# Two-layer hybrid decoder: forgetting attention, retention and a gated feed-forward block

A Trainium2 kernel in Tile, and a series of changes to it. Each change is traced through the code, then its result is given.

The kernel keeps the hidden state as eight `[128, T]` tiles `h` and runs `DEPTH` = 2 layers of forgetting attention, retention heads, output projection and a gated feed-forward block. In the dense products each fp32 operand is split into a rounded high part and a remainder, and three matmuls (high-high, high-low, low-high) accumulate in PSUM. Work is cut into closures that `run` calls one after another, so that weight loads, splits, attention steps and dense matmuls interleave. Short-lived tiles come from tagged rings, such as the four slots of tag `"w"`, and from the phase pools `att` and `ffn`. The framework derives waits from the reads and writes of each tile, and a tile gets its slot at its first write.

## The inputs

The reference program's inputs, by name, type and shape:

~~~text
x: float32 [1, 512, 1024]
meta_tokens: float32 [16, 1024]
attn_norm: float32 [2, 1024]
w_in: float32 [2, 1024, 3592]
b_fgate: float32 [2, 8]
ret_gn: float32 [2, 512]
w_out: float32 [2, 1024, 1024]
ffn_norm: float32 [2, 1024]
w_gate: float32 [2, 1024, 2816]
w_up: float32 [2, 1024, 2816]
w_down: float32 [2, 2816, 1024]
final_norm: float32 [1024]
~~~

## The kernel

This version passes the check below. Parts that the changes do not touch are left out, as marked.

~~~python
import math
from contextlib import ExitStack
import numpy as np
import concourse.bass as bass
import concourse.tile as tile
from concourse import mybir
from concourse._compat import with_exitstack
F32 = mybir.dt.float32
F32R = mybir.dt.float32r
AF = mybir.ActivationFunctionType
ALU = mybir.AluOpType
D = 1024
NK = D // 128
SEQ = 512
META = 16
T = SEQ + META
DEPTH = 2
FH = 8
FP = FH // 2
RH = 4
DFF = 2816
NF = DFF // 128
ROUNDS = ((0, 3), (3, 7), (7, 11), (11, 15), (15, 19), (19, 22))
PLAIN = 3
HB = NK // 2
EPS = 1e-6
NBLK = SEQ // 128
PAD = 128 - META
TP = PAD + T
GAMMA = tuple(1.0 - 2.0 ** (-5 - h) for h in range(RH))
NEG = -1.0e30
HALF = T // 2
@with_exitstack
def hybrid_kernel(ctx, tc, x_t, w_in, w_fl, w_out, w_gate, w_up, w_down, w_last, g_fin, vecs, b_fg, rope, decay, mask, ident, out_t):
    nc = tc.nc
    const = ctx.enter_context(tc.tile_pool(name="const", bufs=1))
    state = ctx.enter_context(tc.tile_pool(name="state", bufs=1))
    wp = ctx.enter_context(tc.tile_pool(name="wp", bufs=2))
    tmp = ctx.enter_context(tc.tile_pool(name="tmp", bufs=2))
    psd = ctx.enter_context(tc.tile_pool(name="psd", bufs=2, space=bass.MemoryType.PSUM))
    psa = ctx.enter_context(tc.tile_pool(name="psa", bufs=4, space=bass.MemoryType.PSUM))
    h = [state.tile([128, T], F32, name=f"h{k}") for k in range(NK)]
    idt = const.tile([128, 128], F32, name="idt")
    nc.gpsimd.dma_start(idt, ident)
    msk = const.tile([128, 128], F32, name="msk")
    nc.gpsimd.dma_start(msk, mask)
    vec = const.tile([128, vecs.shape[1]], F32, name="vec")
    nc.scalar.dma_start(vec, vecs)
    bfg = const.tile([FH, DEPTH], F32, name="bfg")
    nc.gpsimd.dma_start(bfg, b_fg)
    ones = const.tile([128, 128], F32R, name="ones")
    nc.vector.memset(ones.bitcast(F32), 1.0)
    epsc = const.tile([128, 1], F32, name="epsc")
    nc.vector.memset(epsc, EPS)
    onec = const.tile([128, 1], F32, name="onec")
    nc.vector.memset(onec, 1.0)
    p_tiles, pm_tiles, vt_tiles, low_keys = [], [], [], []
    rot = {"p": 0, "pm": 0, "vt": 0}
    phase = {}
    def enter(name):
        if phase:
            phase["cm"].__exit__(None, None, None)
            phase.clear()
        if name:
            phase["cm"] = tc.tile_pool(name=name, bufs=1, reuse_waits="tile")
            phase[name] = phase["cm"].__enter__()
    def enter_att(l):
        enter("att")
        low_keys[:] = [phase["att"].tile([128, T], F32R, name=f"kl{s}") for s in range(2)]
        for s, t in enumerate(low_keys):
            (nc.gpsimd if l else nc.vector).memset(t[64 * (1 - s):64 * (2 - s)].bitcast(F32), 0.0)
        for lst, n, shape in ((p_tiles, 4, [128, TP]), (pm_tiles, 2, [META, 128]), (vt_tiles, 1, [128, TP])):
            lst[:] = [phase["att"].tile(shape, F32, name=f"pd{shape[1]}_{n}_{i}") for i in range(n)]
            for t in lst:
                (nc.gpsimd if l else nc.vector).memset(t[:, 0:PAD], 0.0)
    def take(lst, key):
        t = lst[rot[key] % len(lst)]
        rot[key] += 1
        return t
    def sv(t, real, p0=0, p1=128):
        if real:
            return t[p0:p1, META:T]
        return t[p0:p1, 0:T].rearrange("p (a b) -> p a b", a=2)
    def pv(ps, real, p0=0, p1=128):
        if real:
            return ps[p0:p1, 0, 0:SEQ]
        return ps[p0:p1, :, 0:HALF]
    def pieces(real):
        if real:
            return [(META, T)]
        return [(0, HALF), (HALF, T)]
    def vcol(c):
        return vec[:, c:c + 1]
    def split(hi, lo, src):
        nc.scalar.copy(hi, src)
        nc.vector.tensor_sub(lo, src, hi.bitcast(F32))
    jobs = []
    def fetch(j):
        job = jobs[j]
        if "load" in job:
            job["load"]()
        elif "raw" not in job:
            n = job["src"].shape[1]
            job["raw"] = wp.tile([128, NK, 128], F32, name="raw", tag="raw", bufs=3)
            for c0, c1 in (((0, 2), (2, NK)) if j == 0 else ((0, n),)):
                nc.sync.dma_start(job["raw"][:, c0:c1], job["src"][:, c0:c1])
    def wring(tag):
        pool = phase["ffn"] if tag[0] == "f" else wp
        return pool.tile([128, NK, 128], F32R, name=tag, tag=tag, bufs=2)
    def convert(j, upto=NK):
# ... lines 111 to 114 left out
        if "make" in job:
# ... lines 116 to 120 left out
            return
        n = job["src"].shape[1]
        if "w" not in job:
            job["w"] = [(NK, wp.tile([128, NK, 128], F32R, name="whi", tag="whi"),
                         wp.tile([128, NK, 128], F32R, name="wlo", tag="wlo"))]
            job["split"] = 0
        sub = nc.gpsimd.tensor_sub if job["pool"] else nc.vector.tensor_sub
        while job["split"] < min(n, upto):
            c0 = job["split"]
            c1 = min(n, 2 if j + c0 == 0 else c0 + 4)
            size, hi, lo = job["w"][c0 // job["w"][0][0]]
# ... lines 132 to 134 left out
            sub(lo, job["raw"][:, c0:c1], hi.bitcast(F32))
            job["split"] = c1
    def dense_steps(src, parts, pool=False, banks=False, ahead=(1, 4)):
        j = len(jobs)
        jobs.append({"src": src, "pool": pool})
        def chunk(k0, k, n, xs, cols, ps, done):
            def go():
                convert(j)
                if k == 0:
                    t = [psum_a() for _ in cols] if banks else psum()
                    ps.append(t)
                    ps.append(t if banks else [t[:, b] for b in range(2)])
                size = jobs[j]["w"][0][0]
                _, hi, lo = jobs[j]["w"][(k0 + k) // size]
                wk = (k0 + k) % size
                xh, xl = xs(k)
                for i, (w, x) in enumerate(((hi, xh), (hi, xl), (lo, xh))):
                    for b, (c0, c1) in enumerate(cols):
                        nc.tensor.matmul(ps[1][b][:, 0:c1 - c0], w[:, wk, :], x[:, c0:c1],
                                         start=(k == 0 and i == 0), stop=(k == n - 1 and i == 2))
                if k == n - 1:
                    done(ps[0])
                for half, at_step in enumerate(ahead):
                    if k0 + k == at_step:
                        convert(j + 1, 4 * half + 4)
            return go
        steps = []
        for k0, xs, n, cols, done in parts:
            ps = []
            steps += [chunk(k0, k, n, xs, cols, ps, done) for k in range(n)]
        return steps
    def run(steps):
        for f in steps:
            f()
    def spread(steps, a, b):
        d = (b - a) / max(len(steps) - 1, 1)
        return [(a + i * d, f) for i, f in enumerate(steps)]
    def merge(base, *placed):
        todo = sorted((p for group in placed for p in group), key=lambda p: p[0])
        out = []
        for i, f in enumerate(base):
            while todo and todo[0][0] <= i:
                out.append(todo.pop(0)[1])
            out.append(f)
        return out + [f for _, f in todo]
    def psum():
        return psd.tile([128, 2, 512], F32, name="psd", tag="psd")
    def psum_a():
        return psa.tile([128, 512], F32, name="psa", tag="psa")
    tags = {"tq": ("w", 4), "xsw": ("w", 4), "sq": ("w", 4), "sd": ("w", 4), "ol": ("w", 4), "z": ("w", 4),
            "z2": ("w", 4), "sqh": ("sqh", 1), "sql": ("sql", 1), "r": ("w", 4),
            "sg": ("sg", 1), "R": ("R", 1), "nwt": ("nwt", 1), "ss": ("nwt", 1)}
    def tt(name, dt=F32):
        tag, bufs = tags[name]
        return tmp.tile([128, T], dt, name=name, tag=tag, bufs=bufs)
    def at(tag, dt=F32R, shape=(128, T), bufs=None):
        return phase["att"].tile(list(shape), dt, name=tag, tag=tag, bufs=bufs)
    def fft(tag, dt=F32R, shape=(128, T), bufs=None):
        return phase["ffn"].tile(list(shape), dt, name=tag, tag=tag, bufs=bufs)
    def col_parts(src, cols):
        c_all = slice(cols[0][0], cols[-1][1])
        sh = tt("sqh", F32R)
        sl = tt("sql", F32R)
        split(sh[:, c_all], sl[:, c_all], src[:, c_all])
        return sh, sl
    def col_rstd(parts, n, cols, rname):
        c_all = slice(cols[0][0], cols[-1][1])
        views = [psum_a()[:, 0:c1 - c0] for c0, c1 in cols]
        for i, s in enumerate(parts):
            for v, (c0, c1) in zip(views, cols):
                nc.tensor.matmul(v, ones, s[:, c0:c1], start=(i == 0), stop=(i == len(parts) - 1))
        r = tt(rname)
        a = tt("nwt")
        for v, (c0, c1) in zip(views, cols):
            nc.scalar.activation(r[:, c0:c1], v, AF.Ln, bias=epsc, scale=1.0 / n)
        nc.scalar.activation(r[:, c_all], r[:, c_all], AF.Exp, scale=-0.5)
        nc.vector.tensor_mul(a[:, c_all], r[:, c_all], r[:, c_all])
        for v, (c0, c1) in zip(views, cols):
# ... lines 213 to 215 left out
    RSC = -1.0 / (2.0 * D)
    FULL = ((0, HALF), (HALF, T))
    REAL = ((META, T),)
    def scale_split(st, gcol, cols):
        c = slice(cols[0][0], cols[-1][1])
        st["x"] = []
        for k in range(NK):
            xh = state.tile([128, T], F32R, name=f"xh{k}", tag=f"xh{k}")
            xl = state.tile([128, T], F32R, name=f"xl{k}", tag=f"xl{k}")
            g = vcol(gcol + k)
            nc.scalar.activation(xh[:, c], h[k][:, c], AF.Copy, scale=g)
            nc.vector.scalar_tensor_tensor(xl[:, c], h[k][:, c], g, xh[:, c].bitcast(F32),
                                           ALU.mult, ALU.subtract)
            st["x"].append((xh, xl))
    def squares(st, cols):
        c = slice(cols[0][0], cols[-1][1])
        acc = tt("ss")
        for k in range(NK):
            if k == 0:
                nc.scalar.activation(acc[:, c], h[0][:, c], AF.Square)
            else:
                sq = tt("sq")
                nc.scalar.activation(sq[:, c], h[k][:, c], AF.Square)
                nc.vector.tensor_add(acc[:, c], acc[:, c], sq[:, c])
        st["parts"] = col_parts(acc, cols)
    def rstd(st, cols, rname="R"):
        st["R"] = col_rstd(st["parts"], D, cols, rname)
    def mix_tile(i):
        return at(f"mxh{i}"), at(f"mxl{i}")
    V_ATTN, V_FFN, V_GN = 0, 2 * NK, 4 * NK
    ROWS = ((0, 64), (64, 128))
    def forget_gates(l, st):
        wfr = wp.tile([128, NK, FH], F32, name="wfr", tag="wfr", bufs=1)
        nc.sync.dma_start(wfr, w_fl[l])
        wf = at("pth", shape=(128, NK, 128))
        nc.gpsimd.memset(wf.bitcast(F32), 0.0)
        split(wf[:, :, 0:FH], wf[:, :, 32:32 + FH], wfr)
        psf = [psum_a() for _ in FULL]
        for i in range(2 * NK):
            k, part = i // 2, i % 2
            for ps, (c0, c1) in zip(psf, FULL):
                nc.tensor.matmul(ps[:, 0:c1 - c0], wf[:, k, :], st["x"][k][part][:, c0:c1],
                                 start=(i == 0), stop=(i == 2 * NK - 1))
        z = tt("z")[0:FH]
# ... lines 260 to 264 left out
    def forget_sums(l, st):
        z = st["z"]
        z2 = tt("z2")[0:FH]
        nbfg = tmp.tile([FH, 1], F32, name="nbfg", tag="nbfg")
        nc.vector.tensor_scalar_mul(nbfg, bfg[:, l:l + 1], -1.0)
        nc.vector.scalar_tensor_tensor(z, z, RSC, st["R"][0:FH, :], ALU.mult, ALU.mult)
        nc.scalar.activation(z2, z, AF.Abs, bias=bfg[:, l:l + 1])
        nc.scalar.activation(z2, z2, AF.Exp, scale=-1.0)
        nc.scalar.activation(z2, z2, AF.Ln, bias=onec[0:FH])
        nc.scalar.activation(z, z, AF.Relu, scale=-1.0, bias=nbfg)
        nc.vector.tensor_add(z, z, z2)
        nc.vector.tensor_tensor_scan(z2, z, z, 0.0, ALU.add, ALU.max)
        st["cdr"] = tc.dram_tile([FH, T], F32, name=f"cdr{l}")
        nc.sync.dma_start(st["cdr"], z2)
    def silu(t, last=False):
        nc.scalar.activation(t, t, AF.Silu)
        if last:
            tc.keep_in_program_order(nc.scalar.preload_act_table_set("natural_log_exp_and_others"))
    def transpose_into(src, offs, parts=128, last=128):
        out = []
        for j0 in range(0, len(offs), 4):
            grp = offs[j0:j0 + 4]
            ps = psum_a()
            rows = last if j0 + len(grp) == len(offs) and len(grp) == 1 else 128
            for j, o in enumerate(grp):
                nc.tensor.transpose(ps[0:rows, 128 * j:128 * j + parts], src[:, o:o + rows], idt[0:parts, 0:parts])
            out.append((j0, len(grp), rows, ps[0:rows, 0:128 * len(grp)].rearrange("p (j q) -> p j q", j=len(grp))))
        return out
    def fox_dense(l, g, ly, real, st):
        QC = REAL if real else FULL
        def q_done(ps):
            tq = tt("tq")
            nc.vector.scalar_tensor_tensor(sv(tq, real), pv(ps, real), RSC / 8.0, sv(ly["R"], real), ALU.mult, ALU.mult)
            st["q"] = []
            for s in range(2):
                t = at(f"qs{s}")
                a0, a1 = ROWS[s]
                b0, b1 = ROWS[1 - s]
                nc.scalar.copy(sv(t, real, a0, a1), sv(tq, real, a0, a1))
                nc.vector.tensor_sub(sv(t, real, b0, b1), sv(tq, real, a0, a1), sv(t, real, a0, a1).bitcast(F32))
                st["q"].append(t)
        def k_done(ps):
            tk = tt("tq")
            nc.vector.scalar_tensor_tensor(sv(tk, False), pv(ps, False), RSC, sv(ly["R"], False), ALU.mult, ALU.mult)
            st["k"] = []
            for s in range(2):
                kh = at(f"kh{s}")
                kl = low_keys[s]
                a0, a1 = ROWS[s]
                for b0, b1 in (ROWS[s], ROWS[1 - s]):
                    nc.scalar.copy(kh[b0:b1, :], tk[a0:a1, :])
                nc.vector.tensor_sub(kl[a0:a1, :], tk[a0:a1, :], kh[a0:a1, :].bitcast(F32))
                st["k"].append((kh, kl))
        def v_done(ps):
            vt = take(vt_tiles, "vt")
            for t, (c0, c1) in zip(ps, FULL):
                nc.vector.scalar_tensor_tensor(vt[:, PAD + c0:PAD + c1], t[:, 0:c1 - c0], RSC, ly["R"][:, c0:c1],
                                               ALU.mult, ALU.mult)
            st["vt"] = vt
        first = l + g == 0
        return [dense_steps(w_in[l, 3 * g + i], [(0, lambda k: ly["x"][k], NK, c, f)], not first or i == 2, i == 2,
                            ((), (7, 7))[i] if first and i < 2 else (1, 4))
                for i, (c, f) in enumerate(((QC, q_done), (FULL, k_done), (FULL, v_done)))]
    def fox_steps(g, st, ly, real):
        blocks = list(range(0 if real else -1, NBLK))
        todo = [(s, b) for s in range(2) for b in blocks]
        info = {}
        def values():
            st["v"] = [at(f"vv{s}", shape=(128, 5, 128)) for s in range(2)]
            for j0, n, _, p3 in transpose_into(st["vt"], [128 * j for j in range(5)]):
                for s in range(2):
                    v = st["v"][s][:, j0:j0 + n]
                    a0, a1 = ROWS[s]
                    b0, b1 = ROWS[1 - s]
                    nc.scalar.copy(v[:, :, a0:a1], p3[:, :, a0:a1])
                    nc.vector.tensor_sub(v[:, :, b0:b1], p3[:, :, a0:a1], v[:, :, a0:a1].bitcast(F32))
            st["mt"] = at("mixt", F32)
        def span(b):
            nq = META if b < 0 else 128
            nk = META if b < 0 else META + 128 * (b + 1)
            return nq, nk, (0 if b < 0 else META + 128 * b)
        def scores(s, b):
            nq, nk, q0 = span(b)
            if b == blocks[0]:
                bc = at("bc", F32, bufs=2)
                hd = 2 * g + s
                nc.sync.dma_start(bc, ly["cdr"][hd:hd + 1, :].partition_broadcast(128))
                st["bc"] = bc
            bc = st["bc"]
            segs = FULL if nk == T else ((0, nk),)
            pt = take(pm_tiles, "pm") if b < 0 else take(p_tiles, "p")
            mins = []
            normalise()
            for c0, c1 in segs:
                sc = psum_a()
                for i, kk in enumerate(st["k"][s]):
                    nc.tensor.matmul(sc[0:nq, 0:c1 - c0], st["q"][s][:, q0:q0 + nq], kk[:, c0:c1],
                                     start=(i == 0), stop=(i == 1))
                if c1 == nk:
                    diag = sc[0:nq, c1 - c0 - nq:c1 - c0]
                    nc.vector.tensor_add(diag, diag, msk[0:nq, 0:nq])
                nm = tmp.tile([128, 1], F32, name="nmax", tag="nmax", bufs=6)
                nc.vector.tensor_tensor_reduce(pt[:, PAD + c0:PAD + c1], sc[0:nq, 0:c1 - c0], bc[0:nq, c0:c1],
                                               -1.0, 3.0e38, ALU.add, ALU.min, nm[0:nq])
                mins.append(nm)
            nmax = mins[0]
            if len(mins) > 1:
                nc.vector.tensor_tensor(nmax, mins[0], mins[1], ALU.min)
            if b < 0:
                rsum = tmp.tile([META, 1], F32, name="rsum", tag="rsum", bufs=4)
            else:
                if (s, b) == (0, 0):
                    st["sums"] = tmp.tile([128, NBLK, 2], F32, name="sums", tag="sums")
                rsum = st["sums"][:, b, s:s + 1]
            pr = pt[:, PAD:PAD + nk]
            nc.scalar.activation(pr, pr, AF.Exp, bias=nmax[0:nq], scale=-1.0, accum_out=rsum)
            info[s, b] = pt
            if b < 0:
                info["open"] = (pr, rsum)
            elif (s, b) == todo[-1]:
                nc.vector.reciprocal(st["sums"], st["sums"])
                st["rows"] = tt("tq")
                nc.scalar.copy(st["rows"][:, 0:SEQ].rearrange("p (b s d) -> p b s d", b=NBLK, s=2),
                               st["sums"].unsqueeze(3).broadcast_to([128, NBLK, 2, 64]))
        def normalise():
            if "open" in info:
                pr, rs = info.pop("open")
                nc.vector.reciprocal(rs, rs)
                nc.vector.tensor_scalar_mul(pr, pr, rs)
        def turn(s, b):
            nq, nk, q0 = span(b)
            if b == blocks[0]:
                st["pt"] = (at("pth", shape=(128, 5, T)), at("ptl", shape=(128, 5, T)))
            pth, ptl = st["pt"]
            if (s, b) == todo[-2]:
                normalise()
            for j0, n, _, p3 in transpose_into(info[s, b], [128 * j for j in range(b + 2)], nq):
                split(pth[:, j0:j0 + n, q0:q0 + nq], ptl[:, j0:j0 + n, q0:q0 + nq], p3[:, :, 0:nq])
        def product(s):
            mt, v, pt = st["mt"], st["v"][s], st["pt"]
            a0, a1 = ROWS[s]
            b0, b1 = ROWS[1 - s]
            ol = tt("ol")
            if not real:
                po = psum_a()
                for i, pp in enumerate(pt):
                    nc.tensor.matmul(po[:, 0:META], v[:, 0, :], pp[:, 0, 0:META], start=(i == 0), stop=(i == 1))
                nc.scalar.copy(ol[a0:a1, 0:META], po[b0:b1, 0:META])
                nc.vector.tensor_add(mt[a0:a1, 0:META], po[a0:a1, 0:META], ol[a0:a1, 0:META])
            po = psum_a()
            for j in range(5):
                c0 = max(0, 128 * (j - 1))
                for i, pp in enumerate(pt):
                    nc.tensor.matmul(po[:, c0:SEQ], v[:, j, :], pp[:, j, META + c0:T],
                                     start=(j == 0 and i == 0), stop=(j == 4 and i == 1))
            nc.scalar.copy(ol[a0:a1, META:T], po[b0:b1, :])
            nc.vector.tensor_add(mt[a0:a1, META:T], po[a0:a1, :], ol[a0:a1, META:T])
            if s == 1:
                rb = psum_a()
                for b in range(NBLK):
                    nc.tensor.transpose(rb[:, 128 * b:128 * b + 128], st["rows"][:, 128 * b:128 * b + 128], idt)
                nc.vector.tensor_mul(mt[:, META:T], rb, mt[:, META:T])
                mh, ml = mix_tile(2 * (g % 2))
                split(sv(mh, real), sv(ml, real), sv(mt, real))
                st["mix"] = (mh, ml)
        steps = []
        n = len(todo)
        lag = 3
        for i in range(n + lag):
# ... lines 434 to 437 left out
            if i >= lag:
                s, b = todo[i - lag]
                if s == 1 and b == blocks[0]:
                    steps.append(lambda: product(0))
                steps.append(lambda a=(s, b): turn(*a))
# ... lines 443 to 445 left out
    KOFF = (0, 128, 256, 384, SEQ)
    KLEN = (128, 128, 128, 128, META)
    def ret_dense(l, hd, ly, real, st, which):
        QC = REAL if real else FULL
        def rope_done(nm, rl):
            def go(ps):
# ... lines 452 to 459 left out
                tl = at(nm + "l")
                split(sv(th, rl), sv(tl, rl), sv(t1, rl))
                st[nm] = (th, tl)
            return go
        def v_done(ps):
            vr = at("vr", F32)
            nc.vector.scalar_tensor_tensor(sv(vr, False), pv(ps, False), RSC, sv(ly["R"], False), ALU.mult, ALU.mult)
            st["vr"] = vr
        def g_done(ps):
            sg = tt("sg")
            nc.vector.scalar_tensor_tensor(sv(sg, real), pv(ps, real), RSC, sv(ly["R"], real), ALU.mult, ALU.mult)
            silu(sv(sg, real), True)
            st["sg"] = sg
        base = 3 * FP + 4 * hd
        job = {"q": (0, QC, rope_done("rq", real)), "k": (1, FULL, rope_done("rk", False)),
               "v": (2, FULL, v_done), "g": (3, QC, g_done)}
        return sum([dense_steps(w_in[l, base + job[c][0]], [(0, lambda k: ly["x"][k], NK, job[c][1], job[c][2])], True)
                    for c in which], [])
    def ret_steps(l, hd, st, real):
        QC = REAL if real else FULL
        qlo = META if real else 0
        kept = {}
        def values():
            vh = at("rvh", shape=(128, 5, 128))
            vl = at("rvl", shape=(128, 5, 128))
            mean = tmp.tile([128, 5, 1], F32, name="mean", tag="mean")
            for j0, n, rows, p3 in transpose_into(st["vr"], KOFF, last=META):
                mn = mean[0:rows, j0:j0 + n]
                nc.vector.tensor_reduce(mn, p3, axis=mybir.AxisListType.X, op=ALU.add)
                nc.vector.tensor_scalar_mul(mn, mn, -1.0 / 128.0)
                for j in range(n):
                    nc.scalar.activation(vh[0:rows, j0 + j], p3[:, j], AF.Identity, bias=mn[:, j])
                for j in range(n):
                    nc.vector.scalar_tensor_tensor(vl[0:rows, j0 + j], p3[:, j], mn[:, j],
                                                   vh[0:rows, j0 + j].bitcast(F32), ALU.add, ALU.subtract)
            st["rv"] = (vh, vl)
        def q_start(j):
            return max(qlo, KOFF[j] if j < 4 else SEQ)
        def scores(grp):
            if grp[0] == 0:
                dec = at("dec", F32, (128, T), 1)
                nc.sync.dma_start(dec, decay[hd])
                st["dec"] = dec
            dec = st["dec"]
            (qh, ql), (kh, kl) = st["rq"], st["rk"]
            sd = tt("sd")
            used = 0
            ps = None
            reads = []
            for j in grp:
                q0 = q_start(j)
                d0 = q0 - KOFF[j]
                n = T - q0
                kn = KLEN[j]
                for c0, c1 in (((0, HALF), (HALF, n)) if n > 512 else ((0, n),)):
                    if ps is None or n > 512:
                        ps = psum_a()
                    off = used if len(grp) > 1 else 0
                    sc = ps[0:kn, off:off + c1 - c0]
                    ko = KOFF[j]
                    for i, (a, b) in enumerate(((kh, qh), (kh, ql), (kl, qh))):
                        nc.tensor.matmul(sc, a[:, ko:ko + kn], b[:, q0 + c0:q0 + c1], start=(i == 0), stop=(i == 2))
                    reads.append((kn, slice(used + c0, used + c1), sc, slice(d0 + c0, d0 + c1)))
                kept[j] = (used, grp[0])
                used += n
            for kn, o, sc, dd in reads:
                nc.vector.tensor_mul(sd[0:kn, o], sc, dec[0:kn, dd])
            sh = at("rsh", bufs=2)
            sl = at("rsl", bufs=2)
            full = used if kn == 128 else used - n
            split(sh[:, 0:full], sl[:, 0:full], sd[:, 0:full])
            if full < used:
                split(sh[0:kn, full:used], sl[0:kn, full:used], sd[0:kn, full:used])
            kept["t", grp[0]] = (sh, sl)
        def product(grp):
            vh, vl = st["rv"]
            if grp[0] == 0:
                st["po"] = psum_a()
                st["d"] = at("d", F32, bufs=2)
            po, d = st["po"], st["d"]
            for j in grp:
                used, g0 = kept[j]
                sh, sl = kept["t", g0]
                q0 = q_start(j)
                qa = max(q0, META)
                kn = KLEN[j]
                for i, (a, b) in enumerate(((vh, sh), (vh, sl), (vl, sh))):
                    nc.tensor.matmul(po[:, qa - META:SEQ], a[0:kn, j, :], b[0:kn, used + qa - q0:used + T - q0],
                                     start=(j == 0 and i == 0), stop=(j == 4 and i == 2))
                if j == 0 and not real:
                    pm = psum_a()
                    for i, (a, b) in enumerate(((vh, sh), (vh, sl), (vl, sh))):
                        nc.tensor.matmul(pm[:, 0:META], a[:, 0, :], b[:, 0:META], start=(i == 0), stop=(i == 2))
                    nc.scalar.copy(d[:, 0:META], pm[:, 0:META])
                if j == 4:
                    nc.scalar.copy(d[:, META:T], po)
                    sq = tt("sq")
                    nc.scalar.activation(sv(sq, real), sv(d, real), AF.Square)
                    st["parts"] = col_parts(sq, QC)
        def weigh():
            d, sg = st["d"], st["sg"]
            nc.vector.tensor_mul(sv(d, real), sv(d, real), sv(sg, real))
        def head_norm():
            d = st["d"]
            r = col_rstd(st["parts"], 128, QC, "r")
            gn = tmp.tile([128, 1], F32, name="gn", tag="gn")
            nc.vector.tensor_scalar_mul(gn, vcol(V_GN + l * RH + hd), -1.0 / 256.0)
            nc.vector.scalar_tensor_tensor(sv(d, real), sv(d, real), gn, sv(r, real), ALU.mult, ALU.mult)
        def gate():
            d = st["d"]
            mh, ml = mix_tile(2 * (hd % 2) + 1)
            split(sv(mh, real), sv(ml, real), sv(d, real))
            st["mix"] = (mh, ml)
        G = ((0,), (1,), (2, 3, 4))
        return [values] + [lambda g=g: scores(g) for g in G] + [lambda g=g: product(g) for g in G] + [weigh, head_norm, gate]
    def add_h(m, real):
        def go(ps):
            if isinstance(ps, list):
                for t, (c0, c1) in zip(ps, REAL if real else FULL):
                    nc.vector.tensor_add(h[m][:, c0:c1], t[:, 0:c1 - c0], h[m][:, c0:c1])
            else:
                nc.vector.tensor_add(sv(h[m], real), pv(ps, real), sv(h[m], real))
        return go
    def out_proj(l, rnd, mix, real):
        cols = REAL if real else FULL
        xs = lambda k: mix[k]["mix"]
        return sum([dense_steps(w_out[l, rnd, m2], [(4 * s, xs, 4, cols, add_h(2 * m2 + s, real)) for s in range(2)],
                                True, rnd == 1 and m2 == 1) for m2 in range(NK // 2)], [])
    def ffn(l, st, real, last):
        QC = REAL if real else FULL
        t0 = META if real else 0
        w = (T - t0) // 2
        HC = ((t0, t0 + w), (t0 + w, T))
        xs = lambda k: st["x"][k]
        sgs, acts = {}, {}
        held = []
        def two(t):
            return t[:, t0:T].rearrange("p (a b) -> p a b", a=2)
        def act_tile(f):
            return fft(f"ah{f % 8}"), fft(f"al{f % 8}")
        def g_done(f):
            def go(ps):
                sg = tt("sg")
                nc.vector.scalar_tensor_tensor(sv(sg, real), pv(ps, real), RSC, sv(st["R"], real), ALU.mult, ALU.mult)
                silu(sv(sg, real))
                sgs[f] = sg
            return go
        def u_done(f):
            def go(ps):
                u = tt("tq")
                nc.vector.scalar_tensor_tensor(sv(u, real), pv(ps, real), RSC, sv(st["R"], real), ALU.mult, ALU.mult)
                nc.vector.tensor_mul(sv(u, real), sv(u, real), sv(sgs[f], real))
                fh, fl = act_tile(f)
                split(sv(fh, real), sv(fl, real), sv(u, real))
                acts[f] = (fh, fl)
            return go
        def x_forms(k):
            def go():
                if k == 0:
                    st["t"] = [[fft(f"t{p}{i}", shape=(128, 2, 4, w)) for p in "hl"] for i in range(2)]
                s = fft("S", F32, (128, 6, w), 2)
                a, b = ((h[k][:, c0:c1], h[HB + k][:, c0:c1]) for c0, c1 in HC)
                g0, g1 = vcol(V_FFN + l * NK + k), vcol(V_FFN + l * NK + HB + k)
                nc.scalar.activation(s[:, 0:2], two(h[k]), AF.Copy, scale=g0)
                nc.vector.tensor_sub(s[:, 2], s[:, 1], s[:, 0])
                for i in range(2):
                    nc.vector.scalar_tensor_tensor(s[:, 3 + i], b[1], g1, s[:, 1 + i], ALU.mult, ALU.subtract)
                nc.vector.scalar_tensor_tensor(s[:, 5], a[1], g1, s[:, 4], ALU.mult, ALU.subtract)
                th, tl = (t[:, k % 2] for t in st["t"][k // 2])
                split(th, tl, s[:, 2:6])
            return go
        def t_form(i):
            return lambda k: [t[:, k % 2, i] for t in st["t"][k // 2]]
        def x_block(row, col):
            c0, c1 = HC[col]
            return lambda k: [t[:, c0:c1] for t in st["x"][HB * row + k]]
        def add_job(**job):
            job["ring"] = "f" if len(jobs) % 2 else ""
            jobs.append(job)
            return len(jobs) - 1
        def need(j):
            for i in range(j, min(j + 3, len(jobs))):
                if i <= j or "make" in jobs[i]:
                    convert(i)
        def splits(hi, lo, src):
            nc.scalar.copy(hi, src)
            nc.vector.tensor_sub(lo, src, hi.bitcast(F32))
        def product(j, o, x, bank, fresh, final, n=HB, done=None):
            def chunk(k):
                def go():
                    if k == 0:
                        need(j)
                    _, hi, lo = jobs[j]["w"][0]
                    xh, xl = x(k)
                    for i, (a, b) in enumerate(((hi, xh), (hi, xl), (lo, xh))):
                        nc.tensor.matmul(bank()[:, 0:w], a[:, o + k, :], b, start=(fresh and k == 0 and i == 0),
                                         stop=(k == n - 1 and i == 2), skip_group_check=not (fresh and final))
                    if k == n - 1 and done:
                        done()
                return go
            return [chunk(k) for k in range(n)]
        class Unit:
            def __init__(self, f):
                self.f = f
                self.t = {}
                self.w1 = add_job(load=self.load, make=self.make1, n=NK)
            def rest(self):
                self.w2 = add_job(load=self.load, make=self.make2, n=NK)
                self.w3 = add_job(load=self.load, make=self.make3, n=NK)
            def last(self):
                self.w4 = add_job(load=self.load, make=self.make4, n=HB)
            def load(self):
                if "a" not in self.t:
                    for n, src, pool, tag, bufs in (("a", w_gate, wp, "raw", 3), ("b", w_up, phase["ffn"], "fraw", 2)):
                        self.t[n] = pool.tile([128, NK, 128], F32, name=tag, tag=tag, bufs=bufs)
                        nc.sync.dma_start(self.t[n], src[l, self.f])
            def make1(self, hi, lo):
                splits(hi, lo, self.t["a"])
            def make2(self, hi, lo):
                a, b = self.t["a"], self.t["b"]
                s = self.t["s"] = fft("S", F32, (128, NK, 128), 2)
                nc.vector.tensor_add(s[:, HB:NK], b[:, 0:HB], b[:, HB:NK])
                nc.vector.tensor_sub(s[:, 0:HB], s[:, HB:NK], a[:, 0:HB])
                splits(hi, lo, s)
            def make3(self, hi, lo):
                a, b = self.t["a"], self.t["b"]
                nc.vector.tensor_sub(b[:, 0:HB], a[:, 0:HB], b[:, 0:HB])
                splits(hi, lo, b)
            def make4(self, hi, lo):
                a, s = self.t["a"], self.t["s"]
                nc.vector.tensor_sub(a[:, HB:NK], a[:, HB:NK], s[:, 0:HB])
                splits(hi, lo, a[:, HB:NK])
            def bank(self, n):
                def go():
                    if n not in self.t:
                        if n == "x":
                            self.t["x"] = psum_a()
                        else:
                            ps = self.t["zy"] = psum()
                            self.t["z"], self.t["y"] = ps[:, 0], ps[:, 1]
                    return self.t[n]
                return go
            def keep(self, i):
                def go():
                    if i == 0:
                        self.t["e"] = fft("e", F32, (128, 3, w), 2)
                    with tc.high_priority():
                        nc.scalar.copy(self.t["e"][:, i], self.t["x"][:, 0:w])
                        if i == 2:
                            e3 = self.t["e"][:, 2]
                            nc.vector.tensor_add(e3, self.t["y"][:, 0:w], e3)
                return go
            def done(self):
                e = self.t["e"]
                sg = tt("sg")
                with tc.high_priority():
                    nc.vector.tensor_add(two(sg), self.t["zy"][:, :, 0:w], e[:, 0:2])
                c = slice(t0, T)
                nc.vector.scalar_tensor_tensor(sg[:, c], sg[:, c], RSC, st["R"][:, c], ALU.mult, ALU.mult)
                silu(sg[:, c], self.f == NF - 1)
                u = tt("tq")
                nc.vector.scalar_tensor_tensor(u[:, c], sg[:, c], RSC, st["R"][:, c], ALU.mult, ALU.mult)
                u2 = two(u)
                nc.vector.tensor_mul(u2[:, 0], self.t["x"][:, 0:w], u2[:, 0])
                nc.vector.tensor_mul(u2[:, 1], e[:, 2], u2[:, 1])
                fh, fl = act_tile(self.f)
                split(fh[:, c], fl[:, c], u[:, c])
                acts[self.f] = (fh, fl)
            def head(self):
                x, y, z = (self.bank(n) for n in "xyz")
                return (product(self.w1, 0, x_block(0, 0), x, True, False, done=self.keep(0))
                        + product(self.w1, HB, x_block(1, 0), z, True, True))
            def middle(self):
                x, y = (self.bank(n) for n in "xy")
                return (product(self.w2, 0, t_form(2), x, False, False, done=self.keep(1))
                        + product(self.w2, HB, t_form(0), y, True, False)
                        + product(self.w3, 0, t_form(1), x, False, False, done=self.keep(2)))
            def tail(self):
                x, y = (self.bank(n) for n in "xy")
                return (product(self.w3, HB, t_form(3), x, False, True)
                        + product(self.w4, 0, x_block(1, 1), y, False, True, done=self.done))
        def down_job(p, f0, f1):
            n = f1 - f0
            t = {}
            def load():
                if t:
                    return
                t["r"] = wp.tile([128, NK, 128], F32, name="raw", tag="raw", bufs=3)
                for s in range(2):
                    nc.sync.dma_start(t["r"][:, s * n:s * n + n], w_down[l, 2 * p + s, :, f0:f1])
            return add_job(load=load, make=lambda hi, lo: splits(hi, lo, t["r"][:, 0:2 * n]), n=2 * n)
# ... lines 751 to 811 left out
        else:
            def wide_job(f):
                t = {}
                def load():
                    if not t:
                        t["r"] = wp.tile([128, NK, 128], F32, name="raw", tag="raw", bufs=3)
                        nc.sync.dma_start(t["r"], w_last[f - f0])
                return add_job(load=load, make=lambda hi, lo: splits(hi, lo, t["r"]), n=NK)
# ... lines 820 to 853 left out
            def token_half(t, half):
                y = t["h"][:, half].rearrange("p i c -> p (i c)")
                if half == 0:
                    t["ss"] = tmp.tile([128, 2], F32, name="tss", tag="tss", bufs=2)
                nc.vector.tensor_add(y, t["ps"][:, half], y)
                sq = tt("sq")
                nc.scalar.activation(sq[:, 0:512], y, AF.Square, accum_out=t["ss"][:, half:half + 1])
                nc.vector.tensor_mul(y, y, gain[0][:, 512 * half:512 * half + 512])
            def token_norm(t, b):
                v, r, a = (tmp.tile([128, 1], F32, name=n, tag=n, bufs=2) for n in ("tv", "tr", "ta"))
# ... lines 864 to 891 left out
    def layer(l):
        real = l == DEPTH - 1
        QC = REAL if real else FULL
# ... lines 895 to 897 left out
        def ropes():
            for i, n in enumerate(("cr", "sr")):
                t = at(n, F32)
                nc.sync.dma_start(t, rope[i])
                nc.vector.scalar_tensor_tensor(t, t, RSC, ly["R"], ALU.mult, ALU.mult)
                ly[n] = t
        def fd(g):
            return fox_dense(l, g, ly, real, fox[g])
        def rd(hd, which):
            return ret_dense(l, hd, ly, real, ret[hd], which)
# ... lines 908 to 911 left out
        def start():
            if l == 0:
                for k in range(NK):
                    nc.sync.dma_start(h[k], x_t[k])
                    if k < 2:
                        fetch(k)
            scale_split(ly, V_ATTN + l * NK, FULL)
            squares(ly, FULL)
        def start_ffn():
            scale_split(ff, V_FFN + l * NK, QC)
            squares(ff, QC)
# ... lines 923 to 933 left out
        def ret_places(hd, *places):
            f = rs[hd]
            return list(zip(places, (f[0], f[1], f[2], f[4], f[3], f[5], f[6], f[7], f[8], f[9])))
# ... lines 937 to 975 left out
def kernel(x, meta_tokens, attn_norm, w_in, b_fgate, ret_gn, w_out, ffn_norm, w_gate, w_up, w_down, final_norm):
# ... lines 977 to 991 left out
    def tiles(w):
        n = w.shape[2] // 128
        return w.reshape(DEPTH, w.shape[1] // 128, 128, n, 128).transpose(0, 3, 2, 1, 4)
    def col(v):
        return v.reshape(-1, 128).T
# ... lines 997 to 1018 left out
    for n, v in ins.items():
        v = np.ascontiguousarray(v)
        arrays[n] = v
        args.append(nc.dram_tensor(n, v.shape, mybir.dt.from_np(v.dtype), kind="ExternalInput").ap())
    args.append(nc.dram_tensor("out_t", (SEQ, D), F32, kind="ExternalOutput").ap())
# ... lines 1024 to 1029 left out
~~~

## The check

Each version is built for the chip and then run in the instruction-level simulator with its race detector on. The run must end, and the outputs must be finite and agree with the reference within bounds. A version can fail by a data race (a PSUM bank conflict among them), a semaphore race, a deadlock, NaN or inf, wrong values, a read of memory that it has not written, or a refusal by the build. The simulator fills memory that was never written with NaN and refuses most reads of bytes that still belong to an earlier tile. Tile gives a tile its slot at its first write; tiles of one tag take their slots in the order in which the code first writes them, while other ready work may be reordered; a deadlock over slots is found when the kernel is built.

## Change 1, to the kernel above

~~~diff
--- before.py
+++ after.py
@@ -69,10 +69,10 @@
         low_keys[:] = [phase["att"].tile([128, T], F32R, name=f"kl{s}") for s in range(2)]
         for s, t in enumerate(low_keys):
             (nc.gpsimd if l else nc.vector).memset(t[64 * (1 - s):64 * (2 - s)].bitcast(F32), 0.0)
-        for lst, n, shape in ((p_tiles, 4, [128, TP]), (pm_tiles, 2, [META, 128]), (vt_tiles, 1, [128, TP])):
+        for lst, n, shape in ((p_tiles, 4, [128, TP]), (pm_tiles, 2, [128, 128]), (vt_tiles, 1, [128, TP])):
             lst[:] = [phase["att"].tile(shape, F32, name=f"pd{shape[1]}_{n}_{i}") for i in range(n)]
             for t in lst:
-                (nc.gpsimd if l else nc.vector).memset(t[:, 0:PAD], 0.0)
+                (nc.gpsimd if l else nc.vector).memset(t if lst is pm_tiles else t[:, 0:PAD], 0.0)
     def take(lst, key):
         t = lst[rot[key] % len(lst)]
         rot[key] += 1
@@ -280,14 +280,14 @@
         nc.scalar.activation(t, t, AF.Silu)
         if last:
             tc.keep_in_program_order(nc.scalar.preload_act_table_set("natural_log_exp_and_others"))
-    def transpose_into(src, offs, parts=128, last=128):
+    def transpose_into(src, offs, last=128):
         out = []
         for j0 in range(0, len(offs), 4):
             grp = offs[j0:j0 + 4]
             ps = psum_a()
             rows = last if j0 + len(grp) == len(offs) and len(grp) == 1 else 128
             for j, o in enumerate(grp):
-                nc.tensor.transpose(ps[0:rows, 128 * j:128 * j + parts], src[:, o:o + rows], idt[0:parts, 0:parts])
+                nc.tensor.transpose(ps[0:rows, 128 * j:128 * j + 128], src[:, o:o + rows], idt)
             out.append((j0, len(grp), rows, ps[0:rows, 0:128 * len(grp)].rearrange("p (j q) -> p j q", j=len(grp))))
         return out
     def fox_dense(l, g, ly, real, st):
@@ -364,7 +364,7 @@
                     diag = sc[0:nq, c1 - c0 - nq:c1 - c0]
                     nc.vector.tensor_add(diag, diag, msk[0:nq, 0:nq])
                 nm = tmp.tile([128, 1], F32, name="nmax", tag="nmax", bufs=6)
-                nc.vector.tensor_tensor_reduce(pt[:, PAD + c0:PAD + c1], sc[0:nq, 0:c1 - c0], bc[0:nq, c0:c1],
+                nc.vector.tensor_tensor_reduce(pt[0:nq, PAD + c0:PAD + c1], sc[0:nq, 0:c1 - c0], bc[0:nq, c0:c1],
                                                -1.0, 3.0e38, ALU.add, ALU.min, nm[0:nq])
                 mins.append(nm)
             nmax = mins[0]
@@ -376,7 +376,7 @@
                 if (s, b) == (0, 0):
                     st["sums"] = tmp.tile([128, NBLK, 2], F32, name="sums", tag="sums")
                 rsum = st["sums"][:, b, s:s + 1]
-            pr = pt[:, PAD:PAD + nk]
+            pr = pt[0:nq, PAD:PAD + nk]
             nc.scalar.activation(pr, pr, AF.Exp, bias=nmax[0:nq], scale=-1.0, accum_out=rsum)
             info[s, b] = pt
             if b < 0:
@@ -398,7 +398,7 @@
             pth, ptl = st["pt"]
             if (s, b) == todo[-2]:
                 normalise()
-            for j0, n, _, p3 in transpose_into(info[s, b], [128 * j for j in range(b + 2)], nq):
+            for j0, n, _, p3 in transpose_into(info[s, b], [128 * j for j in range(b + 2)]):
                 split(pth[:, j0:j0 + n, q0:q0 + nq], ptl[:, j0:j0 + n, q0:q0 + nq], p3[:, :, 0:nq])
         def product(s):
             mt, v, pt = st["mt"], st["v"][s], st["pt"]
@@ -482,6 +482,8 @@
         def values():
             vh = at("rvh", shape=(128, 5, 128))
             vl = at("rvl", shape=(128, 5, 128))
+            for t in (vh, vl):
+                nc.gpsimd.memset(t[:, 4].bitcast(F32), 0.0)
             mean = tmp.tile([128, 5, 1], F32, name="mean", tag="mean")
             for j0, n, rows, p3 in transpose_into(st["vr"], KOFF, last=META):
                 mn = mean[0:rows, j0:j0 + n]
@@ -503,6 +505,9 @@
             dec = st["dec"]
             (qh, ql), (kh, kl) = st["rq"], st["rk"]
             sd = tt("sd")
+            if grp[-1] == 4:
+                c = sum(T - q_start(j) for j in grp[:-1])
+                nc.gpsimd.memset(sd[:, c:c + META], 0.0)
             used = 0
             ps = None
             reads = []
~~~

The change makes the pm_tiles 128 partitions tall and zeroed, has transpose_into always transpose all 128 partitions, and adds memsets of block 4 of rvh and rvl and of META columns of sd. Two things are to be checked: whether rows META to 127 of each pm tile are defined whenever turn transposes it, and whether the sd memset covers exactly the columns of block 4.

`enter_att` gives both `pm_tiles` the shape `[128, 128]` and memsets each whole tile, since the list is refilled in place and `lst is pm_tiles` holds. For `b < 0`, `span` returns `nq` = `nk` = 16, so the reduce, the Exp and `normalise` write only rows 0 to 15 of columns 112 to 127. Rows 16 to 127 stay zero through every `take`. The Trainium skill (TensorE: Matmul & The Clock Gate) describes a transpose as a matmul with an identity. Those rows go to columns 16 to 127 of each transposed block, and add nothing to the 16 columns in `p3[:, :, 0:nq]`. `pr` and `rsum` both have 16 partitions.

In `ret_steps`, only the group `(2, 3, 4)` ends in 4. `c` is 272 + 144 = 416, which is `used` at block 4, and that block has 528 - 512 = 16 columns. The memset covers columns 416 to 431 before `tensor_mul` overwrites rows 0 to 15. No other `"w"` tile is first written between the two, so the ring order is kept. `split` and `product` still read only `kn` = 16 rows of block 4, all written.

Verdict: it passes the check.

Result: the version passed the check.

## Change 2, on top of change 1

~~~diff
--- before.py
+++ after.py
@@ -482,8 +482,6 @@
         def values():
             vh = at("rvh", shape=(128, 5, 128))
             vl = at("rvl", shape=(128, 5, 128))
-            for t in (vh, vl):
-                nc.gpsimd.memset(t[:, 4].bitcast(F32), 0.0)
             mean = tmp.tile([128, 5, 1], F32, name="mean", tag="mean")
             for j0, n, rows, p3 in transpose_into(st["vr"], KOFF, last=META):
                 mn = mean[0:rows, j0:j0 + n]
@@ -505,9 +503,6 @@
             dec = st["dec"]
             (qh, ql), (kh, kl) = st["rq"], st["rk"]
             sd = tt("sd")
-            if grp[-1] == 4:
-                c = sum(T - q_start(j) for j in grp[:-1])
-                nc.gpsimd.memset(sd[:, c:c + META], 0.0)
             used = 0
             ps = None
             reads = []
@@ -531,10 +526,7 @@
                 nc.vector.tensor_mul(sd[0:kn, o], sc, dec[0:kn, dd])
             sh = at("rsh", bufs=2)
             sl = at("rsl", bufs=2)
-            full = used if kn == 128 else used - n
-            split(sh[:, 0:full], sl[:, 0:full], sd[:, 0:full])
-            if full < used:
-                split(sh[0:kn, full:used], sl[0:kn, full:used], sd[0:kn, full:used])
+            split(sh[:, 0:used], sl[:, 0:used], sd[:, 0:used])
             kept["t", grp[0]] = (sh, sl)
         def product(grp):
             vh, vl = st["rv"]
@@ -547,9 +539,8 @@
                 sh, sl = kept["t", g0]
                 q0 = q_start(j)
                 qa = max(q0, META)
-                kn = KLEN[j]
                 for i, (a, b) in enumerate(((vh, sh), (vh, sl), (vl, sh))):
-                    nc.tensor.matmul(po[:, qa - META:SEQ], a[0:kn, j, :], b[0:kn, used + qa - q0:used + T - q0],
+                    nc.tensor.matmul(po[:, qa - META:SEQ], a[:, j, :], b[:, used + qa - q0:used + T - q0],
                                      start=(j == 0 and i == 0), stop=(j == 4 and i == 2))
                 if j == 0 and not real:
                     pm = psum_a()
~~~

The change removes the memsets of rvh, rvl and sd, and makes the ret_steps split and product use all 128 partitions for every block. Two things are to be checked: whether rows META to 127 of block 4's columns in sd are written before split reads them, and whether the same rows of block 4 in rvh and rvl are written before the matmul reads them.

`nc.vector.tensor_mul(sd[0:kn, o], sc, dec[0:kn, dd])` is now the only write to `sd`. In the group `(2, 3, 4)`, blocks 2 and 3 have `kn` = 128 and fill columns 0 to 271 and 272 to 415. Block 4 has `KLEN[4]` = 16 and `n` = 528 - 512 = 16, so it fills rows 0 to 15 of columns 416 to 431, and `used` ends at 432. `split(sh[:, 0:used], sl[:, 0:used], sd[:, 0:used])` then reads all 128 rows. Rows 16 to 127 of the last 16 columns were not written by this tile. `sd` takes one of the four `"w"` slots, which it shares with `tq`, `sq`, `ol` and the other names that `tags` gives that tag, so those bytes still belong to earlier tiles of the ring, and the read by `nc.scalar.copy` is refused.

`values` writes `vh[0:rows, j0 + j]` with `rows` = 16 for block 4, so the same rows of `rvh` and `rvl` are unwritten too. That second fault is met later: the matmul of `j` = 4 needs `sh` and `sl`, which this split must write first. On a chip the two faults together would add stale products to columns 496 to 511 of `po`.

Verdict: it reads memory that it has not written, or goes out of bounds.

Result: the version read memory that it had not written, or went out of bounds.

~~~text
RuntimeError: Attempt to read data for sbuf tensor sd_1041 (id: 146) accessed memory that's potentially conflicting with
  - xsw_681 (line 189, id: 108)
  - ol_847 (line 189, id: 128)
~~~

## Change 3, on top of change 1

~~~diff
--- before.py
+++ after.py
@@ -280,7 +280,7 @@
         nc.scalar.activation(t, t, AF.Silu)
         if last:
             tc.keep_in_program_order(nc.scalar.preload_act_table_set("natural_log_exp_and_others"))
-    def transpose_into(src, offs, last=128):
+    def transpose_into(src, offs, parts=128, last=128):
         out = []
         for j0 in range(0, len(offs), 4):
             grp = offs[j0:j0 + 4]
@@ -531,10 +531,7 @@
                 nc.vector.tensor_mul(sd[0:kn, o], sc, dec[0:kn, dd])
             sh = at("rsh", bufs=2)
             sl = at("rsl", bufs=2)
-            full = used if kn == 128 else used - n
-            split(sh[:, 0:full], sl[:, 0:full], sd[:, 0:full])
-            if full < used:
-                split(sh[0:kn, full:used], sl[0:kn, full:used], sd[0:kn, full:used])
+            split(sh[:, 0:used], sl[:, 0:used], sd[:, 0:used])
             kept["t", grp[0]] = (sh, sl)
         def product(grp):
             vh, vl = st["rv"]
@@ -547,9 +544,8 @@
                 sh, sl = kept["t", g0]
                 q0 = q_start(j)
                 qa = max(q0, META)
-                kn = KLEN[j]
                 for i, (a, b) in enumerate(((vh, sh), (vh, sl), (vl, sh))):
-                    nc.tensor.matmul(po[:, qa - META:SEQ], a[0:kn, j, :], b[0:kn, used + qa - q0:used + T - q0],
+                    nc.tensor.matmul(po[:, qa - META:SEQ], a[:, j, :], b[:, used + qa - q0:used + T - q0],
                                      start=(j == 0 and i == 0), stop=(j == 4 and i == 2))
                 if j == 0 and not real:
                     pm = psum_a()
~~~

The change makes the ret_steps split and product use all 128 partitions for every block, and gives transpose_into back a parts parameter that its body does not use. Two things are to be checked: whether rows META to 127 of block 4's columns in sd hold zeros when split reads them, and whether block 4 of rvh and rvl holds zeros in those rows when the matmul reads them.

For the group `(2, 3, 4)`, `c` is (528 - 256) + (528 - 384) = 416, and `nc.gpsimd.memset(sd[:, c:c + META], 0.0)` zeroes columns 416 to 431 in all 128 rows. Blocks 2 and 3 then write 128 rows of columns 0 to 415, and block 4 writes rows 0 to 15 of columns 416 to 431. That write overlaps the memset and comes after it in the code, so it is ordered behind it. `split` with `used` = 432 reads written bytes only, and rows 16 to 127 of block 4 give zeros in both `sh` and `sl`. The groups `(0,)` and `(1,)` have `kn` = 128 and fill every row themselves.

`values` memsets `t[:, 4]` of `vh` and `vl` before the activation and the `scalar_tensor_tensor` overwrite rows 0 to 15. At `j` = 4 the three matmuls read columns 416 to 431 of `sh` or `sl` against block 4, and 112 of the 128 rows are zero times zero. `po[:, 496:512]` gets the 16-row sum. No printed caller passes `parts`, and `last=META` is bound by keyword.

Verdict: it passes the check.

Result: the version passed the check.

## Change 4, on top of change 3

~~~diff
--- before.py
+++ after.py
@@ -280,7 +280,7 @@
         nc.scalar.activation(t, t, AF.Silu)
         if last:
             tc.keep_in_program_order(nc.scalar.preload_act_table_set("natural_log_exp_and_others"))
-    def transpose_into(src, offs, parts=128, last=128):
+    def transpose_into(src, offs, last=128):
         out = []
         for j0 in range(0, len(offs), 4):
             grp = offs[j0:j0 + 4]
@@ -482,8 +482,6 @@
         def values():
             vh = at("rvh", shape=(128, 5, 128))
             vl = at("rvl", shape=(128, 5, 128))
-            for t in (vh, vl):
-                nc.gpsimd.memset(t[:, 4].bitcast(F32), 0.0)
             mean = tmp.tile([128, 5, 1], F32, name="mean", tag="mean")
             for j0, n, rows, p3 in transpose_into(st["vr"], KOFF, last=META):
                 mn = mean[0:rows, j0:j0 + n]
~~~

The change drops the memsets of block 4 of rvh and rvl in values, and removes the parts parameter from transpose_into. Two things are to be checked: whether every caller of transpose_into still binds last as intended, and whether rows META to 127 of block 4 in rvh and rvl hold finite, written values when the 128-partition matmul in product reads them.

The printed calls are `transpose_into(st["vt"], [128 * j for j in range(5)])`, the call in `turn` on `info[s, b]` with one list of offsets, and `transpose_into(st["vr"], KOFF, last=META)`. None passes a third positional argument, and the body does not name `parts`. `last` is therefore 128 for the first two and 16 for the third, as intended.

`KOFF` has five offsets, so the first group covers blocks 0 to 3 with `rows` = 128, and the second covers block 4 with `rows` = 16. The activation writes `vh[0:rows, j0 + j]`, and the `scalar_tensor_tensor` writes the same slice of `vl`. With the memsets gone, nothing writes rows 16 to 127 of block 4 in either tile. In `product`, the first matmul at `j` = 4 takes `a[:, j, :]` from `vh` over all 128 rows and so reads 112 unwritten rows of `rvh`. The `sd` memset still leaves zeros in those rows of `sh` and `sl`, but that does not define the other operand. The version breaks at this read of `rvh`.

Verdict: it reads memory that it has not written, or goes out of bounds.

Result: the version read memory that it had not written, or went out of bounds.

~~~text
RuntimeError: Attempt to read data for sbuf tensor rvh_620 (id: 101) accessed memory that's partially uninitialized
~~~

## Change 5, on top of change 3

~~~diff
--- before.py
+++ after.py
@@ -280,7 +280,7 @@
         nc.scalar.activation(t, t, AF.Silu)
         if last:
             tc.keep_in_program_order(nc.scalar.preload_act_table_set("natural_log_exp_and_others"))
-    def transpose_into(src, offs, parts=128, last=128):
+    def transpose_into(src, offs, last=128):
         out = []
         for j0 in range(0, len(offs), 4):
             grp = offs[j0:j0 + 4]
@@ -505,9 +505,6 @@
             dec = st["dec"]
             (qh, ql), (kh, kl) = st["rq"], st["rk"]
             sd = tt("sd")
-            if grp[-1] == 4:
-                c = sum(T - q_start(j) for j in grp[:-1])
-                nc.gpsimd.memset(sd[:, c:c + META], 0.0)
             used = 0
             ps = None
             reads = []
~~~

The change drops the memset of META columns of sd in scores, and removes the parts parameter from transpose_into. Two things are to be checked: whether rows META to 127 of block 4's columns in sd are written before the 128-partition split reads them, and whether the zeros in block 4 of rvh and rvl suffice to keep those rows out of po.

In the group `(2, 3, 4)`, `tensor_mul` writes `sd[0:kn, o]`. Blocks 2 and 3 have `kn` = 128 and cover columns 0 to 415. Block 4 has `kn` = 16 and covers columns 416 to 431 in rows 0 to 15. `split(sh[:, 0:used], sl[:, 0:used], sd[:, 0:used])` runs with `used` = 432 on all 128 rows. Without the memset, rows 16 to 127 of the last 16 columns have no writer in this tile. `sd` lives in the four-slot `"w"` ring, which the seven `sq` tiles of `squares` and the other names that `tags` gives that tag also use, so the bytes there still belong to earlier tiles of the ring. `nc.scalar.copy` in `split` reads them and is refused.

`values` still zeroes block 4 of `rvh` and `rvl` before rows 0 to 15 are written, so rows 16 to 127 of that operand are zero. The zeros act only in the matmul at `j` = 4, which comes after the split. On a chip stale bytes that are finite would be multiplied by zero and drop out, but the check refuses the read all the same.

Verdict: it reads memory that it has not written, or goes out of bounds.

Result: the version read memory that it had not written, or went out of bounds.

~~~text
RuntimeError: Attempt to read data for sbuf tensor sd_1043 (id: 146) accessed memory that's potentially conflicting with
  - xsw_683 (line 189, id: 108)
  - ol_849 (line 189, id: 128)
~~~
